# A change to a kernel

A Trainium2 kernel in Tile. Each change is traced through the code before it is run; then its result is given, and at the end why.

## The inputs

From the reference program:

~~~python
D_MODEL = 1024
BATCH = 1
SEQ = 1024
DEPTH = 1
GRID_W = 64
HEAD_DIM = 64
N_Q_HEADS = 8
N_KV_HEADS = 2
GQA_GROUP = N_Q_HEADS // N_KV_HEADS
ATTN_WIDTH = N_Q_HEADS * HEAD_DIM
KV_WIDTH = N_KV_HEADS * HEAD_DIM
Q_BLOCK = 128
AXIAL_DIM = HEAD_DIM // 2
ROPE_THETA = 10000.0
CHUNK = 128
N_GROUPS = 8
GMLP_WIDTH = 512
GROUP_DIM = GMLP_WIDTH // N_GROUPS
N_BRANCHES = 2
EPS = 1e-6
IN_SIZES = (ATTN_WIDTH, KV_WIDTH, KV_WIDTH, ATTN_WIDTH,
            GMLP_WIDTH, GMLP_WIDTH, GMLP_WIDTH, N_BRANCHES * D_MODEL)
IN_WIDTH = sum(IN_SIZES)
IN_SPLITS = tuple(int(s) for s in np.cumsum(IN_SIZES)[:-1])
kernel_name = "hybrid_gqa_axialrope_gmlp_gated_merge"
_drawn_inputs = setup_inputs
def setup_inputs(seed: int = 0) -> dict:
    key = jax.random.key(seed)
    ks = jax.random.split(key, 16)
    L = DEPTH
    nrm = lambda k, shape, fan: jax.random.normal(k, shape, jnp.float32) * (fan ** -0.5)
    return {
        "x": jax.random.normal(ks[0], (BATCH, SEQ, D_MODEL), jnp.float32),
        "norm_gain": 1.0 + 0.05 * jax.random.normal(ks[1], (L, D_MODEL), jnp.float32),
        "w_in": nrm(ks[2], (L, D_MODEL, IN_WIDTH), D_MODEL),
        "q_gain": 1.0 + 0.05 * jax.random.normal(ks[3], (L, HEAD_DIM), jnp.float32),
        "k_gain": 1.0 + 0.05 * jax.random.normal(ks[4], (L, HEAD_DIM), jnp.float32),
        "w_proj_attn": nrm(ks[5], (L, ATTN_WIDTH, D_MODEL), ATTN_WIDTH),
        "ln_v_gain": 1.0 + 0.05 * jax.random.normal(ks[6], (L, GMLP_WIDTH), jnp.float32),
        "ln_v_bias": 0.02 * jax.random.normal(ks[7], (L, GMLP_WIDTH), jnp.float32),
        "w_spatial": nrm(ks[8], (L, N_GROUPS, CHUNK, CHUNK), CHUNK),
        "b_spatial": 1.0 + 0.05 * jax.random.normal(ks[9], (L, N_GROUPS, CHUNK), jnp.float32),
        "w_proj_gmlp": nrm(ks[10], (L, GMLP_WIDTH, D_MODEL), GMLP_WIDTH),
        "b_merge": 0.02 * jax.random.normal(ks[11], (L, N_BRANCHES, D_MODEL), jnp.float32),
        "w_out": nrm(ks[12], (L, D_MODEL, D_MODEL), D_MODEL),
        "final_gain": 1.0 + 0.05 * jax.random.normal(ks[13], (D_MODEL,), jnp.float32),
    }
def setup_inputs(seed=0):
    import zlib
    import numpy as np
    out = dict(_drawn_inputs(seed))
    spreads = {}
    factors = {'q_gain': 8.0,
     'k_gain': 8.0,
     'w_proj_attn': 3.203,
     'ln_v_gain': 5.473,
     'ln_v_bias': 29.435,
     'b_spatial': 5.721,
     'b_merge': 8.0}
    for name, (base, spread) in spreads.items():
        noise = np.random.default_rng([zlib.crc32(name.encode()), seed]).standard_normal(out[name].shape)
        drawn = base * np.exp(spread * noise) if base else spread * noise
        out[name] = __import__('jax').numpy.asarray(drawn.astype(out[name].dtype))
    for name, factor in factors.items():
        out[name] = (out[name] * factor).astype(out[name].dtype)
    return out
~~~

## The kernel

This version passes the check below.

~~~python
import math
from contextlib import ExitStack
import concourse.bass as bass
import concourse.tile as tile
from concourse import mybir
from concourse.masks import make_identity
from concourse._compat import with_exitstack
F32 = mybir.dt.float32
F32R = mybir.dt.float32r
F16 = mybir.dt.float16
AF = mybir.ActivationFunctionType
ALU = mybir.AluOpType
AX = mybir.AxisListType
P = 128
NT = 8
D = 1024
EPS = 1e-6
PSCALE = 32768.0
GELU_C = math.sqrt(2.0 / math.pi)
W_VIN, W_Q, W_KV, W_TR, W_PROJ, W_OUT = 0, 4, 8, 10, 38, 46
C_GAIN, C_BM, C_LNG, C_LNB, C_BSP, C_QG, C_QGS, C_KG, C_KGS, C_COS, C_SIN, C_END = (
    0, 8, 24, 28, 32, 544, 608, 672, 736, 800, 1312, 1824)
@with_exitstack
def hybrid_block_kernel(
    ctx: ExitStack,
    tc: tile.TileContext,
    x: bass.AP,
    xT: bass.AP,
    wall: bass.AP,
    cst: bass.AP,
    fgr: bass.AP,
    wsp: bass.AP,
    out: bass.AP,
):
    nc = tc.nc
    act, dve, pool, pe = nc.scalar, nc.vector, nc.gpsimd, nc.tensor
    sb = ctx.enter_context(tc.tile_pool(name="sb", bufs=1))
    ps = ctx.enter_context(tc.tile_pool(name="ps", bufs=1, space=bass.MemoryType.PSUM))
    BUFS = {"xh": 8, "xl": 8, "T16": 3, "P": 2, "p16": 2, "ptr": 4, "og": 2, "rB": 1}
    def t4(tag, name, dt=F32, shape=(P, 1024)):
        return sb.tile(list(shape), dt, tag=tag, bufs=BUFS[tag], name=name)
    def t2(name, dt=F32):
        return sb.tile([P, 512], dt, tag="t2", bufs=4, name=name)
    def t8(tag, bufs, name, dt=F32R):
        return sb.tile([P, 2, 1024], dt, tag=tag, bufs=bufs, name=name)
    def small(name, n=1):
        return sb.tile([P, n], F32, tag=f"sm{n}", bufs=8 if n == 1 else 3, name=name)
    def const(shape, name, dt=F32):
        return sb.tile(shape, dt, tag=name, bufs=1, name=name)
    def ps_s(name):
        return ps.tile([P, 1024], F32, tag="S", bufs=2, name=name)
    def ps_o(name):
        return ps.tile([P, 512], F32, tag="o", bufs=2, name=name)
    def ps_z(name):
        return ps.tile([P, 512], F32, tag="z", bufs=2, name=name)
    def ps_oz(i, name):
        return (ps_z if i % 2 else ps_o)(name)
    def H(h):
        return slice(512 * h, 512 * h + 512)
    def C(c):
        return slice(128 * c, 128 * c + 128)
    def heads(ap):
        return ap.rearrange("p (h d) -> p h d", d=64)
    mhalf = const([P, 16], "mhalf")
    dve.memset(mhalf, -0.5)
    warm = const([P, 1], "warm")
    act.activation(warm, mhalf[:, 0:1], AF.Exp)
    cs = const([P, C_BSP], "cs")
    gain = cs[:, C_GAIN:C_GAIN + 8]
    ident = const([P, P], "ident")
    make_identity(nc, ident)
    identr = const([P, P], "identr", F32R)
    dve.tensor_copy(identr, ident)
    ones = t2("ones")[:, 0:P]
    dve.memset(ones, 1.0)
    def hi_part(eng, hi, raw):
        if eng is pool:
            pool.tensor_scalar(out=hi, in0=raw, scalar1=1.0, scalar2=1.0, op0=ALU.mult, op1=ALU.mult)
        elif eng is act:
            act.copy(hi, raw)
        else:
            dve.tensor_copy(hi, raw)
    def split(hi, lo, raw, eng):
        hi_part(eng, hi, raw)
        dve.tensor_tensor(out=lo, in0=raw, in1=hi.bitcast(F32), op=ALU.subtract)
    def load_w(i, half):
        raw = sb.tile([P, 512], F32, tag="wraw", bufs=3, name=f"wraw{i}{half}")
        nc.sync.dma_start(out=raw, in_=wall[i, :, H(half)])
        return raw
    def stream_w(i, half):
        raw = load_w(i, half)
        hi = sb.tile([P, 512], F32R, tag="wh", bufs=3, name=f"wh{i}{half}")
        lo = sb.tile([P, 512], F32R, tag="wl", bufs=3, name=f"wl{i}{half}")
        split(hi, lo, raw, pool)
        return hi, lo
    def power_rstd(dst, ssq, n, inv):
        dve.tensor_scalar(out=dst, in0=ssq, scalar1=inv, scalar2=EPS, op0=ALU.mult, op1=ALU.add)
        pool.tensor_tensor(out=dst, in0=dst, in1=mhalf[:, 0:n], op=ALU.pow)
    xh, xl = [], []
    xsq = t4("rB", "xsq")
    def load_x(dt):
        raw = t4("T16", f"xraw{dt}")
        hi = t4("xh", f"xh{dt}", F32R)
        lo = t4("xl", f"xl{dt}", F32R)
        for r in ([H(0), H(1)] if dt == 0 else [slice(0, 1024)]):
            nc.sync.dma_start(out=raw[:, r], in_=xT[C(dt), r])
        if dt == 0:
            nc.scalar.dma_start(out=cs, in_=cst[:, 0:C_BSP])
        for r in ([H(0), H(1)] if dt == 0 else [slice(0, 1024)]):
            act.activation(hi[:, r], raw[:, r], AF.Copy, scale=gain[:, dt:dt + 1])
            dve.scalar_tensor_tensor(out=lo[:, r], in0=raw[:, r], scalar=gain[:, dt:dt + 1], in1=hi[:, r].bitcast(F32),
                                     op0=ALU.mult, op1=ALU.subtract)
        xh.append(hi)
        xl.append(lo)
        return raw
    def add_square(dt, raw):
        if dt == 0:
            act.activation(xsq, raw, AF.Square)
        else:
            sq = t4("og", f"xsq{dt}")
            act.activation(sq, raw, AF.Square)
            pool.tensor_tensor(out=xsq, in0=xsq, in1=sq, op=ALU.add)
    def mm3(o, ah, al, bh, bl, start, stop):
        pe.matmul(o, ah, bh, start=start, stop=False)
        pe.matmul(o, ah, bl, start=False, stop=False)
        pe.matmul(o, al, bh, start=False, stop=stop)
    kvb = [ps_oz(b, f"kv{b}") for b in range(4)]
    for i in range(4):
        for j in range(2):
            dt = 2 * i + j
            raw = load_x(dt)
            if j == 0:
                wh, wl = stream_w(W_KV + i // 2, i % 2)
            r = slice(256 * j, 256 * j + 256)
            for tt in range(NT):
                o = kvb[tt // 2][:, 256 * (tt % 2):256 * (tt % 2) + 256]
                mm3(o, xh[dt][:, C(tt)], xl[dt][:, C(tt)], wh[:, r], wl[:, r],
                    dt == 0 and tt % 2 == 0, dt == 7 and tt % 2 == 1)
            add_square(dt, raw)
    kn = t4("T16", "kn")
    vn = t4("T16", "vn")
    for b in range(4):
        src = kvb[b].rearrange("p (t e) -> p t e", e=256)
        r = slice(256 * b, 256 * b + 256)
        act.copy(kn[:, r].rearrange("p (t e) -> p t e", e=128), src[:, :, 0:128])
        dve.tensor_copy(vn[:, r].rearrange("p (t e) -> p t e", e=128), src[:, :, 128:256])
    def nat_weights(first, dts):
        ws = []
        for dt in dts:
            raw = load_w(first + dt // 2, dt % 2)
            if dt % 2 == 0:
                hi = t4("P" if dt < 4 else "p16", f"nh{first}{dt}", F32R)
                lo = t4("ptr", f"nl{first}{dt}", F32R)
            split(hi[:, H(dt % 2)], lo[:, H(dt % 2)], raw, pool)
            ws.append((hi[:, H(dt % 2)], lo[:, H(dt % 2)]))
        return ws
    def nat_group(name, g, ws):
        sp = ps_s(f"{name}{g}")
        for dt in range(8):
            for k in range(2):
                c = C(2 * g + k)
                mm3(sp[:, H(k)], xh[dt][:, c], xl[dt][:, c], ws[dt][0], ws[dt][1], dt == 0, dt == 7)
        return sp
    wq = nat_weights(W_Q, range(8))
    ssp = ps_z("ssx")
    for tt in range(NT):
        pe.matmul(ssp[:, 2 * tt:2 * tt + 2], xsq[:, C(tt)], ones[:, 0:2], start=True, stop=True)
    rstd = const([P, NT], "rstd")
    power_rstd(rstd, ssp[:, 0:16].rearrange("p (t k) -> p t k", k=2)[:, :, 0], NT, 1.0 / D)
    bmh = const([P, 16], "bmh")
    dve.tensor_scalar(out=bmh, in0=cs[:, C_BM:C_BM + 16], scalar1=0.5, scalar2=None, op0=ALU.mult)
    rstdh = const([P, NT], "rstdh")
    dve.tensor_scalar(out=rstdh, in0=rstd, scalar1=0.5, scalar2=None, op0=ALU.mult)
    rsq = const([P, NT], "rsq")
    dve.tensor_tensor(out=rsq, in0=rstd, in1=rstd, op=ALU.mult)
    tabs = sb.tile([P, 4, 1024], F32, tag="vm", bufs=1, name="tabs")
    nc.sync.dma_start(out=tabs[:, 0, :], in_=cst[:, C_COS:C_END])
    gq = t2("gq")
    nc.sync.dma_start(out=gq[:, 0:256], in_=cst[:, C_QG:C_QG + 256])
    dve.tensor_scalar(out=gq[:, 0:128], in0=gq[:, 0:128], scalar1=0.125, scalar2=None, op0=ALU.mult)
    for n, o in ((2, 128), (1, 0)):
        for half in range(2):
            pool.tensor_tensor(
                out=heads(tabs[:, n, H(half)]), in0=heads(tabs[:, 0, H(half)]),
                in1=gq[:, None, o + 64 * half:o + 64 * half + 64].broadcast_to([P, 8, 64]),
                op=ALU.mult)
    Aq, Bq = (heads(tabs[:, 1, H(i)]) for i in range(2))
    Ak, Bk = (heads(tabs[:, 2, H(i)]) for i in range(2))
    def head_norm(src, tmp, t0, n, name):
        act.activation(tmp, src, AF.Square)
        f = small(name, 16)
        f3 = f.rearrange("p (t h) -> p t h", t=n)
        bc = [P, n, 16 // n]
        dve.tensor_reduce(out=f, in_=heads(tmp), axis=AX.X, op=ALU.add)
        dve.tensor_tensor(out=f3, in0=f3, in1=rsq[:, t0:t0 + n, None].broadcast_to(bc), op=ALU.mult)
        power_rstd(f, f, 16, 1.0 / 64)
        dve.tensor_tensor(out=f3, in0=f3, in1=rstd[:, t0:t0 + n, None].broadcast_to(bc), op=ALU.mult)
        dve.tensor_tensor(out=heads(src), in0=heads(src), in1=f[:, :, None].broadcast_to([P, 16, 64]), op=ALU.mult)
    def rope(src, tmp, A, B, n, nh):
        for k in range(n if nh > 2 else nh):
            def pick(ap, shared):
                v = ap.rearrange("p (t h a b c) -> p t h a b c", t=n, h=nh, a=2, b=2)
                return v[:, k] if nh > 2 else v[:, :, k]
            s5, t5 = pick(src, False), pick(tmp, False)
            b5 = B.rearrange("p t (a b c) -> p t a b c", a=2, b=2)
            b5 = b5[:, k:k + 1] if nh > 2 else b5
            for b in range(2):
                pool.tensor_tensor(out=t5[:, :, :, b, :], in0=s5[:, :, :, 1 - b, :],
                                   in1=b5[:, :, :, b, :].broadcast_to([P, 8, 2, 16]), op=ALU.mult)
        s4 = src.rearrange("p (t h d) -> p t h d", t=n, h=nh)
        dve.tensor_tensor(out=s4, in0=s4, in1=A[:, :, None, :].broadcast_to([P, n, nh, 64]), op=ALU.mult)
        dve.tensor_tensor(out=src, in0=src, in1=tmp, op=ALU.add)
    vS = sb.tile([P, 8, 2, 128], F32R, tag="vS", bufs=1, name="vS")
    kT = sb.tile([P, 4, 1024], F32R, tag="kT", bufs=1, name="kT")
    v3 = vn.rearrange("p (t e) -> p t e", e=128)
    pool.tensor_tensor(out=v3, in0=v3, in1=rstd[:, :, None].broadcast_to([P, 8, 128]), op=ALU.mult)
    v4 = vn.rearrange("p (t h d) -> p t h d", h=2, d=64)
    act.copy(vS[:, :, :, 0:64], v4)
    dve.tensor_tensor(out=vS[:, :, :, 64:128], in0=v4, in1=vS[:, :, :, 0:64].bitcast(F32), op=ALU.subtract)
    ktmp = t4("T16", "ktmp")
    head_norm(kn, ktmp, 0, 8, "kf")
    rope(kn, ktmp, Ak, Bk, 8, 2)
    kr4 = kn.rearrange("p (t v d) -> p t v d", v=2, d=64)
    for tt in range(NT):
        kd = t2(f"kd{tt}", F32R).rearrange("p (v s e d) -> p v s e d", v=2, s=2, e=2)
        pt = ps_oz(tt, f"ktp{tt}").bitcast(F32R)
        for v in range(2):
            src = kr4[:, tt, v, None, :].broadcast_to([P, 2, 64])
            act.copy(kd[:, v, 0], src)
            dve.tensor_tensor(out=kd[:, v, 1], in0=src, in1=kd[:, v, 0].bitcast(F32), op=ALU.subtract)
            for s in range(2):
                pe.transpose(pt[:, C(2 * v + s)], kd[:, v, s].rearrange("p e d -> p (e d)"), identr)
        act.copy(kT[:, :, C(tt)], pt.bitcast(F32).rearrange("p (s k) -> p s k", k=128))
    rB = t4("rB", "rB")
    for hh in range(2):
        dg = t2(f"dg{hh}")
        for k in range(4):
            tt = 4 * hh + k
            dve.tensor_scalar(out=dg[:, C(k)], in0=ident, scalar1=rstdh[:, tt:tt + 1], scalar2=None, op0=ALU.mult)
        pt = ps_oz(hh, f"rb{hh}")
        pe.matmul(pt, ones, dg, start=True, stop=True)
        act.copy(rB[:, H(hh)], pt)
    qT = [t8("qT", 4, f"qT{j}") for j in range(4)]
    def q_post(g, qst):
        tmp = t4("T16", f"qtmp{g}")
        head_norm(qst, tmp, 2 * g, 2, f"qf{g}")
        rope(qst, tmp, Aq[:, 2 * g:2 * g + 2], Bq[:, 2 * g:2 * g + 2], 2, 8)
        q4 = qst.rearrange("p (t h d) -> p t h d", h=8, d=64)
        for k in range(2):
            tt = 2 * g + k
            for hh in range(2):
                qs = t2(f"qs{tt}{hh}", F32R).rearrange("p (h d) -> p h d", d=128)
                src = q4[:, k, 4 * hh:4 * hh + 4, :]
                act.copy(qs[:, :, 0:64], src)
                dve.tensor_tensor(out=qs[:, :, 64:128], in0=src, in1=qs[:, :, 0:64].bitcast(F32), op=ALU.subtract)
                pt = ps_oz(hh, f"qtp{tt}{hh}").bitcast(F32R)
                for h in range(4):
                    pe.transpose(pt[:, C(h)], qs[:, h, :], identr)
                for i in range(2):
                    act.copy(qT[2 * hh + i][:, :, C(tt)],
                             pt[:, 256 * i:256 * i + 256].bitcast(F32).rearrange("p (h t) -> p h t", t=128))
    qsts = {}
    for g in range(4):
        sp = nat_group("q", g, wq)
        qsts[g] = t4("og", f"qst{g}")
        act.copy(qsts[g], sp)
        if g:
            q_post(g - 1, qsts[g - 1])
    wv = nat_weights(W_VIN, range(8))
    wsh = t4("og", "wsh", F32R)
    wsl = t4("og", "wsl", F32R)
    wsr = []
    for h in range(2):
        raw = sb.tile([P, 512], F32, tag="wraw", bufs=3, name=f"wspr{h}")
        wsr.append(raw)
        nc.sync.dma_start(out=raw, in_=wsp[:, H(h)])
        split(wsh[:, H(h)], wsl[:, H(h)], raw, pool)
    bsp = t2("bsp")
    nc.sync.dma_start(out=bsp, in_=cst[:, C_BSP:C_BSP + 512])
    bterm = const([P, 4, 128], "bterm")
    for h in range(2):
        pt = ps_oz(h, f"wsum{h}")
        pe.matmul(pt, ones, wsr[h], start=True, stop=True)
        for t in (2 * h, 2 * h + 1):
            for g2 in range(2):
                rows = slice(64 * g2, 64 * g2 + 64)
                dve.scalar_tensor_tensor(
                    out=bterm[rows, t, :], in0=pt[rows, C(2 * (t % 2) + g2)], scalar=cs[rows, C_LNB + t:C_LNB + t + 1],
                    in1=bsp[rows, C(t)], op0=ALU.mult, op1=ALU.add)
    def gelu_of_half(w, t):
        act.activation(t, w, AF.Square, scale=2.0)
        pool.tensor_scalar(out=t, in0=t, scalar1=0.044715, scalar2=1.0, op0=ALU.mult, op1=ALU.add)
        pool.tensor_tensor(out=t, in0=t, in1=w, op=ALU.mult)
        act.activation(t, t, AF.Tanh, scale=2.0 * GELU_C)
        dve.scalar_tensor_tensor(out=t, in0=t, scalar=1.0, in1=w, op0=ALU.add, op1=ALU.mult)
    def v_post(c, w):
        g = t2(f"vg{c}")
        gelu_of_half(w, g)
        st = small(f"st{c}", 6)
        dve.bn_stats(st, g)
        mv = small(f"mv{c}", 2)
        dve.bn_aggr(mv, st)
        rs = small(f"rs{c}")
        power_rstd(rs, mv[:, 1:2], 1, 1.0)
        dve.tensor_scalar(out=g, in0=g, scalar1=mv[:, 0:1], scalar2=rs, op0=ALU.subtract, op1=ALU.mult)
        vhl = t4("T16", f"vv{c}", F32R)
        split(vhl[:, 0:512], vhl[:, 512:1024], g, act)
        return vhl
    def spatial(c, vhl):
        vh, vl = vhl[:, 0:512], vhl[:, 512:1024]
        for hp in range(2):
            pt = ps_oz(hp, f"sp{c}{hp}")
            for k in range(2):
                t = 2 * hp + k
                r = slice(256 * t, 256 * t + 256)
                mm3(pt[:, 256 * k:256 * k + 256], vh[:, C(t)], vl[:, C(t)], wsh[:, r], wsl[:, r], True, True)
            p3 = pt.rearrange("p (k i) -> p k i", k=2)
            for g2 in range(2):
                rows = slice(64 * g2, 64 * g2 + 64)
                act.copy(vm[rows, 2 * hp:2 * hp + 2, C(c)], p3[rows, :, C(g2)])
    for g in range(4):
        sp = nat_group("v", g, wv)
        st = t4("T16", f"vst{g}")
        for k in range(2):
            c = 2 * g + k
            act.activation(st[:, H(k)], sp[:, H(k)], AF.Copy, scale=rstdh[:, c:c + 1])
        if g == 0:
            q_post(3, qsts[3])
            vm = sb.tile([P, 4, 1024], F32, tag="vm", bufs=1, name="vm")
        for k in range(2):
            c = 2 * g + k
            spatial(c, v_post(c, st[:, H(k)]))
    for t in range(4):
        m3 = vm[:, t, :].rearrange("p (c i) -> p c i", i=128)
        dve.scalar_tensor_tensor(out=m3, in0=m3, scalar=cs[:, C_LNG + t:C_LNG + t + 1],
                                 in1=bterm[:, t:t + 1, :].broadcast_to([P, 8, 128]), op0=ALU.mult, op1=ALU.add)
    def z_mm(o, ws, h):
        for dt in range(8):
            wh, wl = ws[dt // 4]
            pe.matmul(o, wh[:, C(dt % 4)], xh[dt][:, H(h)], start=(dt == 0), stop=False)
            pe.matmul(o, wh[:, C(dt % 4)], xl[dt][:, H(h)], start=False, stop=False)
            pe.matmul(o, wl[:, C(dt % 4)], xh[dt][:, H(h)], start=False, stop=(dt == 7))
    def silu2(zp, h, name):
        w = t2(f"{name}w")
        dve.tensor_tensor(out=w, in0=zp, in1=rB[:, H(h)], op=ALU.mult)
        t = t2(f"{name}t")
        act.activation(t, w, AF.Tanh)
        dve.scalar_tensor_tensor(out=t, in0=t, scalar=1.0, in1=w, op0=ALU.add, op1=ALU.mult)
        return t
    def fill_u(et, h, ws):
        zp = ps_z(f"u{et}{h}")
        z_mm(zp, ws, h)
        w = t2(f"uw{et}{h}")
        dve.tensor_tensor(out=w, in0=zp, in1=rB[:, H(h)], op=ALU.mult)
        t = t2(f"ut{et}{h}")
        gelu_of_half(w, t)
        pool.tensor_tensor(out=vm[:, et, H(h)], in0=vm[:, et, H(h)], in1=t, op=ALU.mult)
    def fill_b(et, h, ws):
        zp = ps_z(f"gb{et}{h}")
        z_mm(zp, ws, h)
        t = silu2(zp, h, f"gb{et}{h}")
        pool.tensor_tensor(out=vm[:, et, H(h)], in0=vm[:, et, H(h)], in1=t, op=ALU.mult)
    og, gat = {}, {}
    def fill_a(et, h, ws):
        zp = ps_z(f"ga{et}{h}")
        z_mm(zp, ws, h)
        t = silu2(zp, h, f"ga{et}{h}")
        pool.tensor_tensor(out=t, in0=t, in1=og[et][:, H(h)], op=ALU.mult)
        if h == 0:
            gat[et] = t8("qT", 4, f"gat{et}")
        split(gat[et][:, 0, H(h)], gat[et][:, 1, H(h)], t, act)
    T16 = {}
    def scores(j, qt, h):
        sp = ps_s(f"s{j}{qt}{h}")
        v = j // 2
        qs = qT[j][:, h, C(qt)]
        for hf in range(2):
            pe.matmul(sp[:, H(hf)], qs, kT[:, 2 * v, H(hf)], start=True, stop=False)
            pe.matmul(sp[:, H(hf)], qs, kT[:, 2 * v + 1, H(hf)], start=False, stop=True)
        nm = small(f"nm{j}{qt}{h}")
        dve.tensor_reduce(out=nm, in_=sp, axis=AX.X, op=ALU.max, negate=True)
        Pt = t4("P", f"P{j}{qt}{h}")
        rsum = small(f"rsum{j}{qt}{h}")
        act.activation(Pt, sp, AF.Exp, bias=nm, accum_out=rsum)
        ri = small(f"ri{j}{qt}{h}")
        dve.tensor_scalar(out=ri, in0=rsum, scalar1=1.0 / PSCALE, scalar2=None, op0=ALU.mult)
        dve.reciprocal(ri, ri)
        p16 = t4("p16", f"p16{j}{qt}{h}", F16, (P, 2048))
        pool.tensor_scalar(out=p16[:, 0:1024], in0=Pt, scalar1=ri, scalar2=1.0, op0=ALU.mult, op1=ALU.mult)
        dve.scalar_tensor_tensor(out=p16[:, 1024:2048], in0=Pt, scalar=ri, in1=p16[:, 0:1024],
                                 op0=ALU.mult, op1=ALU.subtract)
        T = t4("T16", f"T{j}{qt}{h}", F16, (P, 16, 128))
        nc.sync.dma_start_transpose(T, p16)
        T16[j, qt, h] = T
    def mix(j, qt):
        v = j // 2
        ot = ps_o(f"o{j}{qt}")
        for a in range(2):
            ph = t4("ptr", f"ph{j}{qt}{a}", F32R).rearrange("p (k h q) -> p k h q", h=2, q=128)
            pl = t4("ptr", f"pl{j}{qt}{a}", F32R).rearrange("p (k h q) -> p k h q", h=2, q=128)
            for h in range(2):
                T = T16[j, qt, h]
                act.copy(ph[:, :, h, :], T[:, 4 * a:4 * a + 4, :])
                pool.tensor_scalar(out=pl[:, :, h, :], in0=T[:, 8 + 4 * a:12 + 4 * a, :], scalar1=1.0, scalar2=1.0,
                                   op0=ALU.mult, op1=ALU.mult)
            for k in range(4):
                kt = 4 * a + k
                for p, last in ((ph, False), (pl, kt == 7)):
                    pe.matmul(ot[:, 0:256], vS[:, kt, v, :], p[:, k].rearrange("p h q -> p (h q)"),
                              start=(kt == 0 and p is ph), stop=last)
        o2 = t2(f"o2{j}{qt}")[0:64, 0:256]
        act.activation(o2, ot[64:128, 0:256], AF.Copy, scale=1.0 / PSCALE)
        if qt == 0:
            og[j] = t4("og", f"og{j}")
        for h in range(2):
            dve.scalar_tensor_tensor(out=og[j][64 * h:64 * h + 64, C(qt)], in0=ot[0:64, C(h)], scalar=1.0 / PSCALE,
                                     in1=o2[:, C(h)], op0=ALU.mult, op1=ALU.add)
    order = ["u0", "b0", "u1", "a0", "b1", "u2", "a1", "b2", "u3", "a2", "b3", "a3"]
    halves = [(o[0], int(o[1]), h) for o in order for h in range(2)]
    ramp = 2
    steps = len(halves) - ramp
    plan = {}
    for i, f in enumerate(halves[ramp:]):
        plan.setdefault(31 if i == steps - 1 else i * 32 // steps, []).append(f)
    hs = [(j, qt, h) for j in range(4) for qt in range(NT) for h in range(2)]
    ws = {}
    base = {"a": 0, "u": 4, "b": 8}
    fill = {"a": fill_a, "u": fill_u, "b": fill_b}
    def run_fill(k, et, h):
        if h == 0:
            ws[k, et] = [stream_w(W_TR + base[k] + et, i) for i in range(2)]
        fill[k](et, h, ws[k, et])
    ahead = 4
    for n in range(ahead):
        scores(*hs[n])
    for f in halves[:ramp]:
        run_fill(*f)
    for n in range(32):
        for m in (2 * n + ahead, 2 * n + ahead + 1):
            if m < 64:
                scores(*hs[m])
        mix(*hs[2 * n][:2])
        for f in plan.get(n, []):
            run_fill(*f)
    gmh = sb.tile([P, 4, 1024], F32R, tag="kT", bufs=1, name="gmh")
    gml = []
    for et in range(4):
        lo = t4("ptr", f"gml{et}", F32R)
        split(gmh[:, et, :], lo, vm[:, et, :], pool)
        gml.append(lo)
    y_hi = sb.tile([P, 4, 1024], F32, tag="vm", bufs=1, name="y47")
    ys = []
    for dt in range(8):
        gates = []
        for b in range(2):
            ws = [stream_w(W_TR + 12 + 8 * b + dt, i) for i in range(2)]
            zp = ps_s(f"g{b}{dt}")
            t = t4("T16", f"gg{b}{dt}")
            for h in range(2):
                z_mm(zp[:, H(h)], ws, h)
                dve.tensor_tensor(out=t[:, H(h)], in0=zp[:, H(h)], in1=rB[:, H(h)], op=ALU.mult)
            act.activation(t, t, AF.Tanh, bias=bmh[:, 8 * b + dt:8 * b + dt + 1])
            gates.append(t)
        y = t4(("P", "p16")[dt // 2], f"y{dt}") if dt < 4 else y_hi[:, dt - 4, :]
        for b in range(2):
            wh, wl = stream_w(W_PROJ + dt, b)
            yp = ps_s(f"y{b}{dt}")
            for h in range(2):
                for et in range(4):
                    if b == 0:
                        gh, gl = gat[et][:, 0, H(h)], gat[et][:, 1, H(h)]
                    else:
                        gh, gl = gmh[:, et, H(h)], gml[et][:, H(h)]
                    c = C(et)
                    pe.matmul(yp[:, H(h)], wh[:, c], gh, start=(et == 0), stop=False)
                    pe.matmul(yp[:, H(h)], wh[:, c], gl, start=False, stop=False)
                    pe.matmul(yp[:, H(h)], wl[:, c], gh, start=False, stop=(et == 3))
            dst = gates[1] if b else y
            for h in range(2):
                dve.scalar_tensor_tensor(out=dst[:, H(h)], in0=gates[b][:, H(h)], scalar=1.0, in1=yp[:, H(h)],
                                         op0=ALU.add, op1=ALU.mult)
        pool.tensor_tensor(out=y, in0=y, in1=gates[1], op=ALU.add)
        ys.append(y)
    yh, yl = [], []
    for dt in range(8):
        hi = t4("xh", f"yh{dt}", F32R)
        lo = t4("xl", f"yl{dt}", F32R)
        split(hi, lo, ys[dt], act)
        yh.append(hi)
        yl.append(lo)
    fg = t4("rB", "fg")
    nc.sync.dma_start(out=fg, in_=fgr)
    wo = []
    def load_wo(dt):
        if dt == 0:
            t = t8("vS", 1, "wo0")
            hl = t[:, 0, :], t[:, 1, :]
        elif dt == 1:
            hl = t4("og", "wo1h", F32R), t4("og", "wo1l", F32R)
        elif dt < 6:
            t = t8("qT", 4, f"wo{dt}")
            hl = t[:, 0, :], t[:, 1, :]
        else:
            if dt == 6:
                load_wo.t = sb.tile([P, 4, 1024], F32R, tag="kT", bufs=1, name="wo67")
            hl = load_wo.t[:, 2 * dt - 12, :], load_wo.t[:, 2 * dt - 11, :]
        for h in range(2):
            split(hl[0][:, H(h)], hl[1][:, H(h)], load_w(W_OUT + dt, h), pool)
        wo.append(hl)
    def out_mm(o, dt, tt, h):
        mm3(o, yh[dt][:, C(tt)], yl[dt][:, C(tt)], wo[dt][0][:, H(h)], wo[dt][1][:, H(h)], dt == 0, dt == 7)
    x_hi = [None]
    def finish(tt, halves):
        if tt < 4:
            xn = t4(("P", "p16")[tt // 2], f"xr{tt}")
        else:
            if tt == 4:
                x_hi[0] = sb.tile([P, 4, 1024], F32, tag="vm", bufs=1, name="xr47")
            xn = x_hi[0][:, tt - 4, :]
        nc.sync.dma_start(out=xn, in_=x[C(tt), :])
        for h in range(2):
            dve.scalar_tensor_tensor(out=xn[:, H(h)], in0=halves[h], scalar=0.5, in1=xn[:, H(h)],
                                     op0=ALU.mult, op1=ALU.add)
        sq = t4("T16", f"sq{tt}")
        ss = small(f"ss{tt}")
        act.activation(sq, xn, AF.Square, accum_out=ss)
        power_rstd(ss, ss, 1, 1.0 / D)
        dve.scalar_tensor_tensor(out=xn, in0=xn, scalar=ss, in1=fg, op0=ALU.mult, op1=ALU.mult)
        nc.sync.dma_start(out=out[C(tt), :], in_=xn)
    sps = [ps_s(f"wos{i}") for i in range(2)]
    banks = [s[:, H(h)] for s in sps for h in range(2)] + [ps_oz(i, f"wo{i}") for i in range(4)]
    for dt in range(8):
        load_wo(dt)
        for tt in range(4):
            for h in range(2):
                out_mm(banks[2 * tt + h], dt, tt, h)
    for tt in range(4):
        finish(tt, [banks[2 * tt], banks[2 * tt + 1]])
    for tt in range(4, 8):
        sp = ps_s(f"wo{tt}")
        for h in range(2):
            for dt in range(8):
                out_mm(sp[:, H(h)], dt, tt, h)
        finish(tt, [sp[:, H(0)], sp[:, H(1)]])
def _layout(a):
    import numpy as np
    f = np.float32
    x = a["x"][0]
    w = a["w_in"][0]
    def nat(cols, per):
        m = w[:, cols].reshape(8 // per, per, 128, -1).transpose(0, 2, 1, 3)
        return m.reshape(8 // per, 128, 1024)
    tr = np.concatenate([w[:, 768:1792], w[:, 2304:4864]], axis=1)
    tr = tr.reshape(8, 128, 28, 128).transpose(2, 1, 0, 3).reshape(28, 128, 1024)
    pj = np.stack([a["w_proj_attn"][0], a["w_proj_gmlp"][0]])
    pj = pj.reshape(2, 4, 128, 8, 128).transpose(3, 2, 0, 1, 4).reshape(8, 128, 1024)
    wall = np.concatenate([nat(slice(1792, 2304), 2), nat(slice(0, 512), 2), nat(slice(512, 768), 4),
                           tr, pj, a["w_out"][0].reshape(8, 128, 1024)])
    t = np.arange(1024)
    inv = f(10000.0) ** (-np.arange(0, 32, 2, dtype=f) / f(32))
    ra = (t // 64).astype(f)[:, None] * inv
    ca = (t % 64).astype(f)[:, None] * inv
    cos = np.concatenate([np.cos(ra), np.cos(ra), np.cos(ca), np.cos(ca)], axis=1)
    sin = np.concatenate([-np.sin(ra), np.sin(ra), -np.sin(ca), np.sin(ca)], axis=1)
    cos, sin = (m.astype(f).reshape(8, 128, 64).transpose(1, 0, 2).reshape(128, 512) for m in (cos, sin))
    def swap(g):
        return g.reshape(2, 2, 16)[:, ::-1].reshape(64)
    def rep(v):
        return np.broadcast_to(v, (128,) + v.shape).reshape(128, -1)
    qg, kg = a["q_gain"][0], a["k_gain"][0]
    bs = np.repeat(a["b_spatial"][0].reshape(4, 2, 128), 64, axis=1).transpose(1, 0, 2).reshape(128, 512)
    cst = np.concatenate([
        a["norm_gain"][0].reshape(8, 128).T, a["b_merge"][0].reshape(16, 128).T,
        a["ln_v_gain"][0].reshape(4, 128).T, a["ln_v_bias"][0].reshape(4, 128).T, bs,
        rep(qg), rep(swap(qg)), rep(kg), rep(swap(kg)), cos, sin], axis=1)
    wsp = a["w_spatial"][0].transpose(2, 0, 1).reshape(128, 1024)
    arrays = [x, x.T, wall, cst, rep(a["final_gain"]), wsp]
    return [np.ascontiguousarray(v) for v in arrays]
_NAMES = ["x", "xT", "wall", "cst", "fgr", "wsp"]
def kernel(**inputs):
    import numpy as _np
    import concourse.bacc as _bacc
    import concourse.tile as _tile
    from concourse import mybir as _mybir
    from concourse.bass_utils import run_bass_kernel_spmd as _run
    ins = {k: _np.asarray(v) for k, v in inputs.items()}
    nc = _bacc.Bacc("TRN2", target_bir_lowering=False, num_devices=1, dynamic_dma_scratch_size=1024)
    arrays, args = {}, []
    for name, a in zip(_NAMES, _layout(ins)):
        arrays[f"in_{name}_dram"] = a
        args.append(nc.dram_tensor(f"in_{name}_dram", a.shape, _mybir.dt.from_np(a.dtype), kind="ExternalInput").ap())
    args.append(nc.dram_tensor("out_0_dram", (1024, 1024), _mybir.dt.float32, kind="ExternalOutput").ap())
    with _tile.TileContext(nc, schedule_with_timeline_sim=True) as tc:
        hybrid_block_kernel(tc, *args)
    r = _run(nc, [arrays], core_ids=[0])
    return r.results[0]["out_0_dram"].reshape(1, 1024, 1024)
~~~

## The check

Each version is built for the chip and then run in the instruction-level simulator with its race detector on. The run must end, and the outputs must be finite and agree with the reference within bounds. A version can fail by a data race, a semaphore race, a deadlock, NaN or inf, wrong values, a read of memory that it has not written, or a refusal by the build. The simulator fills memory that was never written with NaN and refuses most reads of bytes that still belong to an earlier tile. Tile gives a tile its slot at its first write; tiles of one tag take their slots in the order in which the code first writes them, while other ready work may be reordered; a deadlock over slots is found when the kernel is built. The race detector takes semaphore waits and drains, with what follows from them, as order. Queue order serves between TensorE's matmuls and transposes, except in the row-tile case below; on another engine it does not order a compute instruction's write after an earlier compute instruction's read, whatever the distance. It also counts as data races, when nothing orders them, two engines on one PSUM bank and 32-partition quadrant, reads included; two matmuls from different row tiles of one tiling mode into one bank and quadrant; and two Pool instructions in which different Q7 cores both read or both write the same 16 partitions, the cores being counted from each operand's start partition. A wait on an engine's compute instruction covers its earlier compute instructions. Most reads of SBUF or PSUM bytes last written under another tensor's name are refused, padding included.

## Change 1, to the kernel above

~~~diff
--- before.py
+++ after.py
@@ -67,7 +67,7 @@
     act.activation(warm, mhalf[:, 0:1], AF.Exp)
     cs = const([P, C_BSP], "cs")
     gain = cs[:, C_GAIN:C_GAIN + 8]
-    ident = const([P, P], "ident")
+    ident = t2("ident")[:, 0:P]
     make_identity(nc, ident)
     identr = const([P, P], "identr", F32R)
     dve.tensor_copy(identr, ident)
@@ -138,7 +138,7 @@
                     dt == 0 and tt % 2 == 0, dt == 7 and tt % 2 == 1)
             add_square(dt, raw)
     kn = t4("T16", "kn")
-    vn = t4("T16", "vn")
+    vn = t4("og", "vn")
     for b in range(4):
         src = kvb[b].rearrange("p (t e) -> p t e", e=256)
         r = slice(256 * b, 256 * b + 256)
@@ -161,7 +161,7 @@
                 c = C(2 * g + k)
                 mm3(sp[:, H(k)], xh[dt][:, c], xl[dt][:, c], ws[dt][0], ws[dt][1], dt == 0, dt == 7)
         return sp
-    wq = nat_weights(W_Q, range(8))
+    wv = nat_weights(W_VIN, range(8))
     ssp = ps_z("ssx")
     for tt in range(NT):
         pe.matmul(ssp[:, 2 * tt:2 * tt + 2], xsq[:, C(tt)], ones[:, 0:2], start=True, stop=True)
@@ -173,19 +173,67 @@
     dve.tensor_scalar(out=rstdh, in0=rstd, scalar1=0.5, scalar2=None, op0=ALU.mult)
     rsq = const([P, NT], "rsq")
     dve.tensor_tensor(out=rsq, in0=rstd, in1=rstd, op=ALU.mult)
-    tabs = sb.tile([P, 4, 1024], F32, tag="vm", bufs=1, name="tabs")
-    nc.sync.dma_start(out=tabs[:, 0, :], in_=cst[:, C_COS:C_END])
-    gq = t2("gq")
-    nc.sync.dma_start(out=gq[:, 0:256], in_=cst[:, C_QG:C_QG + 256])
-    dve.tensor_scalar(out=gq[:, 0:128], in0=gq[:, 0:128], scalar1=0.125, scalar2=None, op0=ALU.mult)
-    for n, o in ((2, 128), (1, 0)):
-        for half in range(2):
-            pool.tensor_tensor(
-                out=heads(tabs[:, n, H(half)]), in0=heads(tabs[:, 0, H(half)]),
-                in1=gq[:, None, o + 64 * half:o + 64 * half + 64].broadcast_to([P, 8, 64]),
-                op=ALU.mult)
-    Aq, Bq = (heads(tabs[:, 1, H(i)]) for i in range(2))
-    Ak, Bk = (heads(tabs[:, 2, H(i)]) for i in range(2))
+    wsh = t4("og", "wsh", F32R)
+    wsl = t4("og", "wsl", F32R)
+    wsr = []
+    for h in range(2):
+        raw = sb.tile([P, 512], F32, tag="wraw", bufs=3, name=f"wspr{h}")
+        wsr.append(raw)
+        nc.sync.dma_start(out=raw, in_=wsp[:, H(h)])
+        split(wsh[:, H(h)], wsl[:, H(h)], raw, pool)
+    bsp = t2("bsp")
+    nc.sync.dma_start(out=bsp, in_=cst[:, C_BSP:C_BSP + 512])
+    bterm = const([P, 4, 128], "bterm")
+    for h in range(2):
+        pt = ps_o(f"wsum{h}")
+        pe.matmul(pt, ones, wsr[h], start=True, stop=True)
+        for t in (2 * h, 2 * h + 1):
+            for g2 in range(2):
+                rows = slice(64 * g2, 64 * g2 + 64)
+                dve.scalar_tensor_tensor(
+                    out=bterm[rows, t, :], in0=pt[rows, C(2 * (t % 2) + g2)], scalar=cs[rows, C_LNB + t:C_LNB + t + 1],
+                    in1=bsp[rows, C(t)], op0=ALU.mult, op1=ALU.add)
+    rB = t4("rB", "rB")
+    for hh in range(2):
+        dg = t2(f"dg{hh}")
+        for k in range(4):
+            tt = 4 * hh + k
+            dve.tensor_scalar(out=dg[:, C(k)], in0=identr.bitcast(F32), scalar1=rstdh[:, tt:tt + 1], scalar2=None, op0=ALU.mult)
+        pt = ps_oz(hh, f"rb{hh}")
+        pe.matmul(pt, ones, dg, start=True, stop=True)
+        act.copy(rB[:, H(hh)], pt)
+    def gelu_of_half(w, t):
+        act.activation(t, w, AF.Square, scale=2.0)
+        pool.tensor_scalar(out=t, in0=t, scalar1=0.044715, scalar2=1.0, op0=ALU.mult, op1=ALU.add)
+        pool.tensor_tensor(out=t, in0=t, in1=w, op=ALU.mult)
+        act.activation(t, t, AF.Tanh, scale=2.0 * GELU_C)
+        dve.scalar_tensor_tensor(out=t, in0=t, scalar=1.0, in1=w, op0=ALU.add, op1=ALU.mult)
+    def v_post(c, w):
+        g = t2(f"vg{c}")
+        gelu_of_half(w, g)
+        st = small(f"st{c}", 6)
+        dve.bn_stats(st, g)
+        mv = small(f"mv{c}", 2)
+        dve.bn_aggr(mv, st)
+        rs = small(f"rs{c}")
+        power_rstd(rs, mv[:, 1:2], 1, 1.0)
+        dve.tensor_scalar(out=g, in0=g, scalar1=mv[:, 0:1], scalar2=rs, op0=ALU.subtract, op1=ALU.mult)
+        vh = sb.tile([P, 512], F32R, tag="wh", bufs=3, name=f"vh{c}")
+        vl = sb.tile([P, 512], F32R, tag="wl", bufs=3, name=f"vl{c}")
+        split(vh, vl, g, act)
+        return vh, vl
+    def spatial(c, vhl):
+        vh, vl = vhl
+        for hp in range(2):
+            pt = ps_oz(hp, f"sp{c}{hp}")
+            for k in range(2):
+                t = 2 * hp + k
+                r = slice(256 * t, 256 * t + 256)
+                mm3(pt[:, 256 * k:256 * k + 256], vh[:, C(t)], vl[:, C(t)], wsh[:, r], wsl[:, r], True, True)
+            p3 = pt.rearrange("p (k i) -> p k i", k=2)
+            for g2 in range(2):
+                rows = slice(64 * g2, 64 * g2 + 64)
+                act.copy(vm[rows, 2 * hp:2 * hp + 2, C(c)], p3[rows, :, C(g2)])
     def head_norm(src, tmp, t0, n, name):
         act.activation(tmp, src, AF.Square)
         f = small(name, 16)
@@ -210,6 +258,55 @@
         s4 = src.rearrange("p (t h d) -> p t h d", t=n, h=nh)
         dve.tensor_tensor(out=s4, in0=s4, in1=A[:, :, None, :].broadcast_to([P, n, nh, 64]), op=ALU.mult)
         dve.tensor_tensor(out=src, in0=src, in1=tmp, op=ALU.add)
+    def q_post(g, qst):
+        tmp = t4("og", f"qtmp{g}")
+        head_norm(qst, tmp, 2 * g, 2, f"qf{g}")
+        rope(qst, tmp, Aq[:, 2 * g:2 * g + 2], Bq[:, 2 * g:2 * g + 2], 2, 8)
+        q4 = qst.rearrange("p (t h d) -> p t h d", h=8, d=64)
+        for k in range(2):
+            tt = 2 * g + k
+            qs = t4("ptr", f"qs{tt}", F32R).rearrange("p (h d) -> p h d", d=128)
+            act.copy(qs[:, :, 0:64], q4[:, k])
+            dve.tensor_tensor(out=qs[:, :, 64:128], in0=q4[:, k], in1=qs[:, :, 0:64].bitcast(F32), op=ALU.subtract)
+            for hh in range(2):
+                pt = ps_o(f"qtp{tt}{hh}").bitcast(F32R)
+                for h in range(4):
+                    pe.transpose(pt[:, C(h)], qs[:, 4 * hh + h, :], identr)
+                for i in range(2):
+                    act.copy(qT[2 * hh + i][:, :, C(tt)],
+                             pt[:, 256 * i:256 * i + 256].bitcast(F32).rearrange("p (h t) -> p h t", t=128))
+    vm = sb.tile([P, 4, 1024], F32, tag="vm", bufs=1, name="vm")
+    vst = {}
+    def v_group(g):
+        sp = nat_group("v", g, wv)
+        for k in range(2):
+            c = 2 * g + k
+            if c % 4 == 0:
+                vst["t"] = t8("qT", 4, f"vst{c}", F32)
+            vst[c] = vst["t"][:, c % 4 // 2, H(c % 2)]
+            act.activation(vst[c], sp[:, H(k)], AF.Copy, scale=rstdh[:, c:c + 1])
+    def v_finish(g):
+        for c in (2 * g, 2 * g + 1):
+            spatial(c, v_post(c, vst[c]))
+    v_group(0)
+    v_group(1)
+    v_finish(0)
+    ktmp = t4("T16", "ktmp")
+    rtk = t8("qT", 4, "rtk", F32)
+    tq = t4("T16", "tabq")
+    tabq = [tq[:, H(i)] for i in range(2)]
+    nc.sync.dma_start(out=rtk[:, 0, :], in_=cst[:, C_COS:C_END])
+    gq = t2("gq")
+    nc.sync.dma_start(out=gq[:, 0:256], in_=cst[:, C_QG:C_QG + 256])
+    dve.tensor_scalar(out=gq[:, 0:128], in0=gq[:, 0:128], scalar1=0.125, scalar2=None, op0=ALU.mult)
+    for tab, o in (((rtk[:, 1, H(0)], rtk[:, 1, H(1)]), 128), (tabq, 0)):
+        for half in range(2):
+            pool.tensor_tensor(
+                out=heads(tab[half]), in0=heads(rtk[:, 0, H(half)]),
+                in1=gq[:, None, o + 64 * half:o + 64 * half + 64].broadcast_to([P, 8, 64]),
+                op=ALU.mult)
+    Aq, Bq = (heads(t) for t in tabq)
+    Ak, Bk = (heads(rtk[:, 1, H(i)]) for i in range(2))
     vS = sb.tile([P, 8, 2, 128], F32R, tag="vS", bufs=1, name="vS")
     kT = sb.tile([P, 4, 1024], F32R, tag="kT", bufs=1, name="kT")
     v3 = vn.rearrange("p (t e) -> p t e", e=128)
@@ -217,7 +314,6 @@
     v4 = vn.rearrange("p (t h d) -> p t h d", h=2, d=64)
     act.copy(vS[:, :, :, 0:64], v4)
     dve.tensor_tensor(out=vS[:, :, :, 64:128], in0=v4, in1=vS[:, :, :, 0:64].bitcast(F32), op=ALU.subtract)
-    ktmp = t4("T16", "ktmp")
     head_norm(kn, ktmp, 0, 8, "kf")
     rope(kn, ktmp, Ak, Bk, 8, 2)
     kr4 = kn.rearrange("p (t v d) -> p t v d", v=2, d=64)
@@ -231,109 +327,29 @@
             for s in range(2):
                 pe.transpose(pt[:, C(2 * v + s)], kd[:, v, s].rearrange("p e d -> p (e d)"), identr)
         act.copy(kT[:, :, C(tt)], pt.bitcast(F32).rearrange("p (s k) -> p s k", k=128))
-    rB = t4("rB", "rB")
-    for hh in range(2):
-        dg = t2(f"dg{hh}")
-        for k in range(4):
-            tt = 4 * hh + k
-            dve.tensor_scalar(out=dg[:, C(k)], in0=ident, scalar1=rstdh[:, tt:tt + 1], scalar2=None, op0=ALU.mult)
-        pt = ps_oz(hh, f"rb{hh}")
-        pe.matmul(pt, ones, dg, start=True, stop=True)
-        act.copy(rB[:, H(hh)], pt)
-    qT = [t8("qT", 4, f"qT{j}") for j in range(4)]
-    def q_post(g, qst):
-        tmp = t4("T16", f"qtmp{g}")
-        head_norm(qst, tmp, 2 * g, 2, f"qf{g}")
-        rope(qst, tmp, Aq[:, 2 * g:2 * g + 2], Bq[:, 2 * g:2 * g + 2], 2, 8)
-        q4 = qst.rearrange("p (t h d) -> p t h d", h=8, d=64)
-        for k in range(2):
-            tt = 2 * g + k
-            for hh in range(2):
-                qs = t2(f"qs{tt}{hh}", F32R).rearrange("p (h d) -> p h d", d=128)
-                src = q4[:, k, 4 * hh:4 * hh + 4, :]
-                act.copy(qs[:, :, 0:64], src)
-                dve.tensor_tensor(out=qs[:, :, 64:128], in0=src, in1=qs[:, :, 0:64].bitcast(F32), op=ALU.subtract)
-                pt = ps_oz(hh, f"qtp{tt}{hh}").bitcast(F32R)
-                for h in range(4):
-                    pe.transpose(pt[:, C(h)], qs[:, h, :], identr)
-                for i in range(2):
-                    act.copy(qT[2 * hh + i][:, :, C(tt)],
-                             pt[:, 256 * i:256 * i + 256].bitcast(F32).rearrange("p (h t) -> p h t", t=128))
+    v_group(2)
+    v_finish(1)
+    v_group(3)
+    v_finish(2)
+    wq = nat_weights(W_Q, range(8))
     qsts = {}
+    qT = None
     for g in range(4):
         sp = nat_group("q", g, wq)
-        qsts[g] = t4("og", f"qst{g}")
+        if g == 0:
+            v_finish(3)
+            for t in range(4):
+                m3 = vm[:, t, :].rearrange("p (c i) -> p c i", i=128)
+                dve.scalar_tensor_tensor(out=m3, in0=m3, scalar=cs[:, C_LNG + t:C_LNG + t + 1],
+                                         in1=bterm[:, t:t + 1, :].broadcast_to([P, 8, 128]),
+                                         op0=ALU.mult, op1=ALU.add)
+        qsts[g] = t4("T16", f"qst{g}")
         act.copy(qsts[g], sp)
+        if g == 1:
+            qT = [t8("qT", 4, f"qT{j}") for j in range(4)]
         if g:
             q_post(g - 1, qsts[g - 1])
-    wv = nat_weights(W_VIN, range(8))
-    wsh = t4("og", "wsh", F32R)
-    wsl = t4("og", "wsl", F32R)
-    wsr = []
-    for h in range(2):
-        raw = sb.tile([P, 512], F32, tag="wraw", bufs=3, name=f"wspr{h}")
-        wsr.append(raw)
-        nc.sync.dma_start(out=raw, in_=wsp[:, H(h)])
-        split(wsh[:, H(h)], wsl[:, H(h)], raw, pool)
-    bsp = t2("bsp")
-    nc.sync.dma_start(out=bsp, in_=cst[:, C_BSP:C_BSP + 512])
-    bterm = const([P, 4, 128], "bterm")
-    for h in range(2):
-        pt = ps_oz(h, f"wsum{h}")
-        pe.matmul(pt, ones, wsr[h], start=True, stop=True)
-        for t in (2 * h, 2 * h + 1):
-            for g2 in range(2):
-                rows = slice(64 * g2, 64 * g2 + 64)
-                dve.scalar_tensor_tensor(
-                    out=bterm[rows, t, :], in0=pt[rows, C(2 * (t % 2) + g2)], scalar=cs[rows, C_LNB + t:C_LNB + t + 1],
-                    in1=bsp[rows, C(t)], op0=ALU.mult, op1=ALU.add)
-    def gelu_of_half(w, t):
-        act.activation(t, w, AF.Square, scale=2.0)
-        pool.tensor_scalar(out=t, in0=t, scalar1=0.044715, scalar2=1.0, op0=ALU.mult, op1=ALU.add)
-        pool.tensor_tensor(out=t, in0=t, in1=w, op=ALU.mult)
-        act.activation(t, t, AF.Tanh, scale=2.0 * GELU_C)
-        dve.scalar_tensor_tensor(out=t, in0=t, scalar=1.0, in1=w, op0=ALU.add, op1=ALU.mult)
-    def v_post(c, w):
-        g = t2(f"vg{c}")
-        gelu_of_half(w, g)
-        st = small(f"st{c}", 6)
-        dve.bn_stats(st, g)
-        mv = small(f"mv{c}", 2)
-        dve.bn_aggr(mv, st)
-        rs = small(f"rs{c}")
-        power_rstd(rs, mv[:, 1:2], 1, 1.0)
-        dve.tensor_scalar(out=g, in0=g, scalar1=mv[:, 0:1], scalar2=rs, op0=ALU.subtract, op1=ALU.mult)
-        vhl = t4("T16", f"vv{c}", F32R)
-        split(vhl[:, 0:512], vhl[:, 512:1024], g, act)
-        return vhl
-    def spatial(c, vhl):
-        vh, vl = vhl[:, 0:512], vhl[:, 512:1024]
-        for hp in range(2):
-            pt = ps_oz(hp, f"sp{c}{hp}")
-            for k in range(2):
-                t = 2 * hp + k
-                r = slice(256 * t, 256 * t + 256)
-                mm3(pt[:, 256 * k:256 * k + 256], vh[:, C(t)], vl[:, C(t)], wsh[:, r], wsl[:, r], True, True)
-            p3 = pt.rearrange("p (k i) -> p k i", k=2)
-            for g2 in range(2):
-                rows = slice(64 * g2, 64 * g2 + 64)
-                act.copy(vm[rows, 2 * hp:2 * hp + 2, C(c)], p3[rows, :, C(g2)])
-    for g in range(4):
-        sp = nat_group("v", g, wv)
-        st = t4("T16", f"vst{g}")
-        for k in range(2):
-            c = 2 * g + k
-            act.activation(st[:, H(k)], sp[:, H(k)], AF.Copy, scale=rstdh[:, c:c + 1])
-        if g == 0:
-            q_post(3, qsts[3])
-            vm = sb.tile([P, 4, 1024], F32, tag="vm", bufs=1, name="vm")
-        for k in range(2):
-            c = 2 * g + k
-            spatial(c, v_post(c, st[:, H(k)]))
-    for t in range(4):
-        m3 = vm[:, t, :].rearrange("p (c i) -> p c i", i=128)
-        dve.scalar_tensor_tensor(out=m3, in0=m3, scalar=cs[:, C_LNG + t:C_LNG + t + 1],
-                                 in1=bterm[:, t:t + 1, :].broadcast_to([P, 8, 128]), op0=ALU.mult, op1=ALU.add)
+    q_post(3, qsts[3])
     def z_mm(o, ws, h):
         for dt in range(8):
             wh, wl = ws[dt // 4]
@@ -408,7 +424,7 @@
                 for p, last in ((ph, False), (pl, kt == 7)):
                     pe.matmul(ot[:, 0:256], vS[:, kt, v, :], p[:, k].rearrange("p h q -> p (h q)"),
                               start=(kt == 0 and p is ph), stop=last)
-        o2 = t2(f"o2{j}{qt}")[0:64, 0:256]
+        o2 = sb.tile([64, 256], F32, tag="o2", bufs=1, name=f"o2{j}{qt}")
         act.activation(o2, ot[64:128, 0:256], AF.Copy, scale=1.0 / PSCALE)
         if qt == 0:
             og[j] = t4("og", f"og{j}")
@@ -417,7 +433,7 @@
                                      in1=o2[:, C(h)], op0=ALU.mult, op1=ALU.add)
     order = ["u0", "b0", "u1", "a0", "b1", "u2", "a1", "b2", "u3", "a2", "b3", "a3"]
     halves = [(o[0], int(o[1]), h) for o in order for h in range(2)]
-    ramp = 2
+    ramp = 4
     steps = len(halves) - ramp
     plan = {}
     for i, f in enumerate(halves[ramp:]):
~~~

### Trace

1. Hunks in order.
 - `ident` moves from its own 512-byte tag to tag `t2`.
 - `vn` moves from `T16` to `og`.
 - The first weights after the K/V pass become `wv`; `wsh`, `wsl`, `bsp`, `bterm` and `rB` are built early, and `dg` reads `identr.bitcast(F32)`.
 - `vh`/`vl` use tags `wh`/`wl`; `qtmp` uses `og`; `qs` uses `ptr` with [P,1024]; `qtp` uses PSUM `o` only.
 - `vst` and `rtk` use tag `qT`; `tabq` and `qst` use `T16`; `tabs` is gone and `vm` is written directly.
 - V groups are interleaved ahead of Q; `wq` loads after V group 3.
 - `o2` gets its own tag, [64,256], bufs 1.
 - `ramp` goes from 2 to 4, which alters `steps` and `plan`.

2. Space, in bytes per partition.
 - xh+xl 65536, T16 12288, P 8192, p16 8192, ptr 16384, og 8192, rB 4096, qT 32768, vm 16384, kT 16384, vS 8192, t2 8192, wraw+wh+wl 18432: 223232.
 - identr 512, bterm 2048, cs 128, o2 1024: 226944.
 - Small constants about 256, and the `sm` tags 256+192+96+96 = 640: 227840.
 - 224 KiB is 229376; less the requested scratch of 1024 leaves 228352. The sum fits by a few hundred bytes. Any allocation inside `make_identity` is not printed.

3. `ident`: can a later `t2` tile overwrite it while it is in use? Its readers are only `dve.tensor_copy(identr, ident)`; `dg` now reads `identr`, a constant of exact zeros and ones. `ones` stays live until the `rb` matmuls. The sequence ident, ones, bsp, dg0, dg1 needs a fifth tile only after ident is free. Closed.

4. `og`, two slots: vn, wsh, then wsl. `wsl` must wait for `vn`, whose last reader, the `vS` subtraction, is written much later in the code. Does that reader depend on `wsl`? Its chain is the Pool multiply by `rstd`, `act.copy(vS...)` and the subtraction; `vS` is the first tile of its tag and `rstd` needs only xsq. Nothing in the chain needs wsl, so it is ready work and can be scheduled early. Meanwhile wspr0 and wspr1 hold two wraw slots, and the chain needs none. No cycle. `qtmp0` follows `spatial(7)`, which frees wsh and wsl.

5. `T16`, three slots: kn, tabq, ktmp. `qst0` and `qst1` take the slots of kn and ktmp after the K work, while tabq stays live to `q_post(3)`. `qst2` needs qst0 released, hence `q_post(0)` finished.

6. `ptr`, four slots, all filled by wq's `nl` tiles, which are read up to Q group 3. `q_post(0)` writes `qs0` in `ptr`, so it waits for group 3. Does group 3 wait for `q_post(0)`? Group 3 needs an `S` slot. S has two: group 2 takes group 0's after the copy to qst0, and group 3 takes group 1's after the copy to qst1. Both copies have slots by step 5. Group 2's own copy is blocked on qst0, but group 3 does not need it. Group 3 finishes, nl is released, qs0 is written, qst0 is freed and qst2 follows. This is tight, with no cycle found.

7. Tag `qT`, four slots: vst0, rtk, vst4, then qT0..3. `vst[c]` for c=0..3 uses `[:, c%4//2, H(c%2)]`, four distinct halves; c=4..7 uses the second tile. vst4 ends at `v_finish(3)`, and rtk ends with K's rope and the building of tabq. The four qT tiles therefore get slots at g=1.

8. `o2`: it was `t2(...)[0:64, 0:256]`; the new tile has the same shape and writer. ACT writes all of it before the DVE reads. Partitions 0..63 are used as before. Closed.

9. `ramp = 4`. The halves are u0h0, u0h1, b0h0, b0h1, u1h0, u1h1, a0h0, a0h1, and so on; a0h0 and a0h1 are indices 6 and 7. `steps` = 24-4 = 20, and the plan key is `i * 32 // 20`.
 - a0h0: i=2, n = 64//20 = 3.
 - a0h1: i=3, n = 96//20 = 4.
 Under `ramp = 2` the steps were 22: i=4 gave n=5, and i=5 gave 160//22 = 7.

10. What must exist by then? `fill_a` does `pool.tensor_tensor(out=t, in0=t, in1=og[et][:, H(h)], ...)`. `mix(0, qt)` runs at n=qt and writes `og[j][64*h:64*h+64, C(qt)]`, 128 columns for each qt. H(0) is qt 0..3, complete after mix at n=3: a0h0 just fits. H(1) is qt 4..7, complete only after n=7. At n=4, after `mix(0,4)`, only columns 512..639 are written; columns 640..1023 are not.

11. Could reordering rescue it? Dependencies come from accesses in program order. `mix(0,5)`, `mix(0,6)` and `mix(0,7)` come later in the code, so their writes are ordered after this read as write-after-read, never before it. og0's slot was last written by a `qtmp` (all [P,1024]), so the unwritten columns still hold another tile's bytes. The simulator refuses such a read.

12. The remaining fills.
 - a1 (indices 12, 13; i=8, 9): n=12 and 14. H(1) needs `mix(1,7)` at n=15, so columns 896..1023 are also missing.
 - a2 (i=14, 15): n=22 and 24 against 19 and 23, fine.
 - a3 (i=18, 19): n=28 and 31 against 27 and 31, fine.

13. Does an early `gat0` deadlock the build before that? It is first written for n=3 and needs qT0 free, whose last reader is scores index 15, issued at n=5. Scores use S, P, p16, T16 and small tags; mix uses o, ptr, o2 and og. None of these is held by fill_a's t2, wh, wl or z tiles. The fill waits and scores proceed. No cycle.

14. Weighing: space and slots appear to hold, with the narrowest points at a few hundred spare bytes and the S/ptr/T16 chain of step 6. The read of og0's columns 640..1023 in `fill_a(0, 1)` is certain on every schedule and comes before a1's shortfall. The forecast is a refused read of bytes that still belong to an earlier tile.

Verdict before the run: it reads memory that it has not written, or goes out of bounds (chance of passing: 3 in 100).

### Result

The version read memory that it had not written, or went out of bounds.

~~~text
RuntimeError: Attempt to read data for sbuf tensor og0_1834 (id: 254) accessed memory that's potentially conflicting with
  - qtmp2_1443 (line 41, id: 185)
~~~

## Trying a fix

Steps 10 and 11 found it, and step 12 found the same slip at `a1`. `og0_1834` (id 254) is the tile read too early; `qtmp2_1443` (line 41, id 185) is the `qtmp` whose bytes remain. Reordering `order` delays both fills and keeps `ramp = 4`.

~~~diff
--- before.py
+++ after.py
@@ -432,5 +432,5 @@
             dve.scalar_tensor_tensor(out=og[j][64 * h:64 * h + 64, C(qt)], in0=ot[0:64, C(h)], scalar=1.0 / PSCALE,
                                      in1=o2[:, C(h)], op0=ALU.mult, op1=ALU.add)
-    order = ["u0", "b0", "u1", "a0", "b1", "u2", "a1", "b2", "u3", "a2", "b3", "a3"]
+    order = ["u0", "b0", "u1", "b1", "a0", "u2", "b2", "a1", "u3", "a2", "b3", "a3"]
     halves = [(o[0], int(o[1]), h) for o in order for h in range(2)]
     ramp = 4
~~~

The halves of a0 now fall at n=6 and 8, needing 3 and 7; a1 at 16 and 17, needing 11 and 15. a2 stays at 22 and 24, a3 at 28 and 31. Each pair remains adjacent, so two of three weight slots suffice; og0 and og1 are released before og2 and og3 need them. Space is unchanged. A race reported only later in the run remains the main risk, but a pass is likely. Chance of passing: 88 in 100.

The patched version passed the check.

The pass confirms that with `ramp = 4` kept, the reordered fills read only written columns and their slots allow it; the patched version was not run on a chip. This cures the fault: both late halves now follow their writers. It gives up the early places of a0 and a1, with b1 and b2 moved ahead. Going back to `ramp = 2` would also satisfy the bound, but would undo that line of the change.

## Why change 1 failed

The rule comes from `mix`, which writes one `C(qt)` of `og[j]` for each n, and from `fill_a`, which reads a whole `H(h)`: a half (et, h) needs n of at least `8 * et + 4 * h + 3`. No line enforced it; the arithmetic of `ramp = 2` met it, at 160//22 = 7 and 352//22 = 16. By the code, a chip would gate with leftover data and give wrong output (not run).

The trace in hindsight. Steps 9 to 11 decided it, and they hold: n = 4 for a0h1, unwritten columns, and no reordering to rescue them. Step 12's second shortfall also recounts: a1h1 at 288//20 = 14 against 15; the patched version has it at 352//20 = 17. Step 2 left the inside of `make_identity` open; reaching the simulator shows that the allocation fitted. The same fact settles the slot doubts of steps 4, 6 and 13: the build found no deadlock.

To carry over. When a change moves consumer work earlier in an interleaved plan, recompute for each consumer half the iteration at which its last producer column is written, here 8·et + 4·h + 3, and compare it with the plan's key.
